# A change to a kernel

A Trainium2 kernel in raw Bass. Each change is traced through the code before it is run; then its result is given, and at the end why.

## The inputs

From the reference program:

~~~python
D_MODEL = 1024
BATCH = 1
SEQ = 256
DEPTH = 1
D_PLE = 256
RWKV_WIDTH = D_MODEL // 2
RWKV_HEAD = 64
RWKV_HEADS = RWKV_WIDTH // RWKV_HEAD
DECAY_LORA = 64
AAA_LORA = 64
GATE_LORA = 128
GN_EPS = RWKV_HEAD * 1e-5
DIFF_WIDTH = D_MODEL // 2
DIFF_HEADS = 4
DIFF_HEAD_DIM = DIFF_WIDTH // DIFF_HEADS // 2
SUBLN_EPS = 1e-5
Q_BLOCK = 128
D_FF = 4 * D_MODEL
NORM_EPS = 1e-6
RWKV_COLS = 3 * RWKV_WIDTH + DECAY_LORA + AAA_LORA + GATE_LORA
ATTN_COLS = 3 * DIFF_WIDTH
GATE_COLS = 2 * D_MODEL
IN_COLS = RWKV_COLS + ATTN_COLS + GATE_COLS
DEPTH_2 = 2
HEAD_DIM = 64
N_HEADS = D_MODEL // HEAD_DIM
D_MIX = N_HEADS * HEAD_DIM
H_A = N_HEADS // 2
H_B = N_HEADS - H_A
H_C = N_HEADS // 2
H_D = N_HEADS - H_C
D_FF_2 = 256 * ((8 * D_MODEL + 3 * 256 - 1) // (3 * 256))
FFN_RES_WEIGHT = 0.5
MOBA_BLOCK = 256
MOBA_TOPK = 3
MOBA_Q_BLOCK = 64
DILATED_BRANCHES = ((128, 1), (512, 4), (2048, 16))
ROPE_THETA = 10000.0
RMS_EPS = 1e-6
N_EVEN = (DEPTH_2 + 1) // 2
def setup_inputs(seed=0):
    out = dict(first_inputs(seed))
    for name, value in second_inputs(seed + 1).items():
        if name != "x":
            out[name + "_2"] = value
    return out
def setup_inputs(seed=0):
    import zlib
    import numpy as np
    out = dict(_drawn_inputs(seed))
    spreads = {}
    factors = {'rwkv_w2': 8.0,
     'rwkv_a0': 3.825,
     'rwkv_a2': 4.428,
     'rwkv_k_k': 7.146,
     'rwkv_k_a': 3.362,
     'rwkv_lnx_w': 3.559,
     'rwkv_lnx_b': 8.0,
     'lam_k1': 2.771,
     'lam_k2': 4.343,
     'norm_ple_g': 8.0,
     'norm_ffn1_2': 4.858,
     'norm_mix_2': 3.583,
     'g_q_b_2': 8.0,
     'g_k_b_2': 8.0,
     'b_f_2': 3.969,
     'g_q_c_2': 8.0,
     'g_k_c_2': 22.07,
     'g_q_d_2': 24.315,
     'g_k_d_2': 23.197,
     'norm_ffn2_2': 5.701}
    for name, (base, spread) in spreads.items():
        noise = np.random.default_rng([zlib.crc32(name.encode()), seed]).standard_normal(out[name].shape)
        drawn = base * np.exp(spread * noise) if base else spread * noise
        out[name] = jnp.asarray(drawn.astype(out[name].dtype))
    for name, factor in factors.items():
        out[name] = (out[name] * factor).astype(out[name].dtype)
    return out
~~~

## The kernel

This version passes the check below. Parts that the changes do not touch are left out, as marked.

~~~python
import math
from contextlib import ExitStack
import numpy as np
import concourse.bass as bass
from concourse import mybir
F = mybir.dt.float32
R = mybir.dt.float32r
ALU = mybir.AluOpType
ACT = mybir.ActivationFunctionType
AX = mybir.AxisListType
S = 256
D = 1024
# ... lines 13 to 17 left out
NRAW = 3
NSPL = 3
PIECE = 2048
FINE = 2
PAIRS = 4
# ... lines 23 to 28 stand in the diff
RWKV_ORDER = (1536, 512, 768, 0, 256, 1024, 1280)
LN_EXP = "natural_log_exp_and_others"
def stream_plan():
    plan = []
    def cols(name, layer, kt, c0, n, w):
        for c in range(c0, c0 + n, w):
            plan.append((name, layer, 0, kt, c, w))
    def deep(name, layer, kt, c0, w=1024):
        per = PIECE // w
        for k in range(0, kt, per):
            plan.append((name, layer, k, per, c0, w))
    def into_x(name, layer, kt, turn=0):
        for k in range(turn, turn + kt - 4, 2):
# ... lines 42 to 63 left out
    for layer in range(2):
# ... lines 65 to 78 left out
    at, n = {}, 0
    for name, w in COLS:
        at[name] = n
# ... lines 82 to 88 left out
    at, n = {}, 0
    for name, w in CONSTS:
        at[name] = (n, w)
# ... lines 92 to 94 left out
    at, n = const_at()
# ... lines 96 to 135 left out
    at, n = {}, 0
    for name, w in SMALL:
        at[name] = (n, w)
        n += w
    return at, n
class Sig:
    def __init__(self, sem):
        self.sem = sem
        self.n = 0
    def add(self):
        self.n += 1
        return self.n
class Named(Sig):
    def __init__(self, sem):
        Sig.__init__(self, sem)
        self.at = {}
# ... lines 152 to 163 left out
def program(nc, ws, xin, pin, colsin, constin, smallin, rowin, out):
    plan = stream_plan()
    CA, NCOL = col_at()
    KA, NK = const_at()
    SA, NS_ = small_at()
    with ExitStack() as ctx:
        def sem(name):
            return ctx.enter_context(nc.semaphore(name))
# ... lines 172 to 177 left out
        raw_in = [sem(f"raw_in{i}") for i in range(NRAW)]
# ... lines 179 to 185 left out
        lo_ready = sem("lo_ready")
        used = Sig(sem("piece_used"))
        full = [sem(f"bank_full{i}") for i in range(8)]
        free = [sem(f"bank_free{i}") for i in range(8)]
        dve_own = sem("dve_own")
        act_own = sem("act_own")
        h_hi = Sig(sem("h_hi"))
        h_lo = Sig(sem("h_lo"))
        x_squared = Sig(sem("x_squared"))
        pool_own = sem("pool_own")
        rstd_ready = Sig(sem("rstd_ready"))
        factors = Sig(sem("token_factors"))
        diag_ready = Sig(sem("diag_ready"))
        c_part = Sig(sem("c_part"))
        c_ready = Sig(sem("c_ready"))
# ... lines 201 to 203 left out
        eye_v = Sig(sem("with_eye"))
        diff_a = Sig(sem("diff_act"))
        diff_v = Sig(sem("diff_dve"))
        gate_a = Sig(sem("gate_act"))
        merge_v = Sig(sem("merge_dve"))
        merge_a = Sig(sem("merge_act"))
# ... lines 210 to 215 stand in the diff
        fin_p = Sig(sem("final_pool"))
        fin_a = Sig(sem("final_act"))
        tab_ready = Sig(sem("rope_tables"))
        qn_a = [Sig(sem(f"qk_act{j}")) for j in range(2)]
        qn_v = [Sig(sem(f"qk_dve{j}")) for j in range(2)]
        fg_a = Sig(sem("forget_act"))
        fg_v = Sig(sem("forget_dve"))
        head_a = Sig(sem("head_act"))
        head_v = Sig(sem("head_dve"))
# ... lines 225 to 233 left out
        raw = [fixed(f"raw{i}", [128, PIECE]) for i in range(NRAW)]
        hi = [fixed(f"hi{i}", [128, PIECE], R) for i in range(NSPL)]
        lo = [fixed(f"lo{i}", [128, PIECE], R) for i in range(NSPL)]
        zeros = lo[NSPL - 1][:, 0:512]
        X = fixed("X", [128, 2, D])
# ... lines 239 to 251 left out
        class Arena:
            def __init__(self, start=0):
                self.p = arena0 + start
            def __call__(self, shape, dt=F):
                size = 4 * int(np.prod(shape[1:]))
                names[0] += 1
                t = at(f"a{names[0]}", shape, dt, self.p)
                self.p += (size + 31) // 32 * 32
                assert self.p <= arena_end, (self.p - arena0, arena_end - arena0)
                return t
            def here(self):
                return self.p - arena0
        banks = [ctx.enter_context(nc.psum_tensor(f"ps{i}", [128, 512], F)) for i in range(8)]
# ... lines 265 to 273 left out
        def cK(name, i):
            o, _ = KA[name]
# ... lines 276 to 279 left out
        by_half = [st[:, 12:13], st[:, 13:14]]
# ... lines 281 to 299 left out
        BT = ar([128, 4, 2, 128])
        KT = ar([128, 4, 2, 128])
# ... lines 302 to 360 left out
        rl = [fa([128, 2, S]) for _ in range(2)]
        pr = fa([128, 2, S])
        pH = fa([128, 2, S], R)
        pL = fa([128, 2, S], R)
        plo = fa([128, 2, D])
        frow = fa([128, D])
        sgt = Arena(0)([128, 2, D])
        ga_ = Arena(0)
        aH = ga_([128, 22, S], R)
        aL = ga_([128, 22, S], R)
        sgm = [ga_([128, 2, S]) for _ in range(2)]
        sgs = [ga_([128, 2, S]) for _ in range(2)]
        ups = [ga_([128, 2, S]) for _ in range(2)]
# ... lines 374 to 379 stand in the diff
        Q = ta([128, 8, S])
        KK = ta([128, 8, S])
        VV = ta([128, 2, D])
        w8s = [[ta([128, 2, 512]) for _ in range(2)] for _ in range(2)]
        gqt, gqst, gkt, gkst = [ta([128, 2, 64]) for _ in range(4)]
        cf0 = ta.here()
        cf = ta([8, 2, S])
        fg_rep = Arena(ta.here())([8, 128])
        wfh = ta([128, 64], R)
        wfl = ta([128, 64], R)
        fgb = ta([128, 384], R)
        selr = ta([128, 16], R)
        Eb = [ta([128, 2, 384]) for _ in range(PAIRS)]
# ... lines 393 to 402 left out
        uses = [0] * 8
# ... lines 404 to 410 left out
        freed = {}
        next_piece = [0]
        asked = {}
        def emit(kind, **fields):
            for eng in [k for k in fields if k in due]:
                cur[0] = max(cur[0], due[eng]) + fields.pop(eng)
                due[eng] = cur[0]
                cur[0] += HANDOVER
            fields["kind"] = kind
            script.append(fields)
            return fields
        def take(scratch=False):
            b = idle_banks.pop(0)
            uses[b] += 1
            fills[b] += not scratch
            cur[0] = max(cur[0], bank_due[b])
            return Slot(b, uses[b], fills[b])
        def give(sl):
            idle_banks.append(sl.b)
            bank_due[sl.b] = cur[0]
# ... lines 431 to 433 left out
        def room(n):
            while len(idle_banks) < n:
                yield None
        def unmet(need):
            if asked.get(id(need[0]), 0) < need[1]:
                asked[id(need[0])] = need[1]
# ... lines 440 to 445 stand in the diff
        def emit_hi(j):
            wanted["hi"].add(j)
            freed_due[j - NSPL] = cur[0]
            emit_wanted()
        def emit_lo(j):
            wanted["lo"].add(j)
            emit_wanted()
# ... lines 453 to 465 stand in the diff
        def lo_next():
            return next_split["lo"] in wanted["lo"] and next_split["lo"] < next_split["hi"]
        def emit_wanted():
# ... lines 469 to 472 left out
        def hi_track():
            while True:
                while not hi_next():
                    yield None
                yield "act", freed_due.get(next_split["hi"] - NSPL, 0.0)
# ... lines 478 to 489 left out
        def cols_step(i, j, u, k, nk, src, slot, needs, wide=False):
# ... lines 491 to 493 left out
            emit("wide" if wide else "cols", pe=FINE * 0.36, i=i, a=j + 128 * u, o=u, k0=k, nk=nk, src=src, slot=slot,
                 opens=k == 0 and (wide or u == 0), closes=k + FINE == nk and (wide or u == 1),
                 need=unmet(needs(k + FINE - 1)))
# ... lines 497 to 571 left out
        def wide_two(jobs, needs):
            i0 = next_piece[0]
            sls = {}
            def out(n):
                evac = jobs[n][4]
# ... lines 577 to 596 left out
        def rows_part(i, b, h, k, kt, per, cut, src, slot, need, opens, closes, uses):
            if src == "h":
                cur[0] = max(cur[0], h_due[b, kt // 4])
            cur[0] = max(cur[0], lo_due[i])
            emit("rows", pe=3 * 0.227, i=i, b=b, c=cut, k=k, kt=kt, per=per, src=src, slot=slot, opens=opens,
                 closes=closes, uses=uses, need=unmet(need))
        def rows_mat(name, layer, kts, c, width, src, needs, evac, holds=False):
# ... lines 604 to 608 left out
            for n in range(np_):
# ... lines 610 to 612 left out
                for b in range(2):
                    for h in range(nh):
                        closes = n == np_ - 1
                        last = (b, h) == (1, nh - 1)
                        for k in range(per):
                            kt = n * per + k
                            rows_part(i, b, h, k, kt, per, 512 * h, src, sl[b, h], needs(kt, b), kt == 0,
                                      kt == kts - 1, last and k == per - 1 and not closes)
                            yield "pe"
                        if last:
                            freed[i] = (full[sl[b, h].b], sl[b, h].f) if closes else (used.sem, used.add())
                            next_piece[0] += 1
                            emit_hi(i + NSPL)
                        if closes:
                            evac(sl[b, h], b, h)
                            if not holds:
                                give(sl[b, h])
# ... lines 630 to 636 stand in the diff
                yield "pe", have(kt)
            yield from room(4)
            sl = {(b, h): take() for b in range(2) for h in range(2)}
            for n in range((kts - 4) // 2):
# ... lines 641 to 659 stand in the diff
                yield from split(i)
                steps = [(b, k) for b in range(2) for k in range(4)]
                if have and h == 0:
                    steps = [(b, k) for k in range(4) for b in range(2)]
                late = 0
                for b, k in steps:
                    kt = (kts - 4 + k + turn) % kts
                    if have:
                        yield from known(kt)
# ... lines 669 to 689 left out
        def rows_by_half(name, layer, src, needs, evac, nm):
            for h in range(2):
                yield from room(2)
                sl = [take(), take()]
                for n in range(2):
# ... lines 695 to 697 left out
                    for b in range(2):
                        for k in range(4):
                            kt = 4 * n + k
# ... lines 701 to 707 left out
                    freed[i] = (full[sl[1].b], sl[1].f) if n else (used.sem, used.add())
# ... lines 709 to 714 left out
        def spread(gen, steps, every=2):
            steps = list(steps)
# ... lines 717 to 723 left out
        xt = {(b, h): (x_in[b][h], 16) for b in range(2) for h in range(2)}
# ... lines 725 to 854 left out
        def x_add(factor):
            def evac(sl, b, h):
# ... lines 857 to 863 left out
        def weave(tracks, fill, pool=(), depth=0):
# ... lines 865 to 872 left out
            def turn(x):
# ... lines 874 to 917 left out
        nm = Norm("norm_mix_g", table=False)
# ... lines 919 to 941 left out
        state = {}
        def have(n):
# ... lines 944 to 976 left out
        def rwkv_keys():
# ... lines 978 to 981 left out
            sums = []
# ... lines 983 to 1254 left out
        def diff():
# ... lines 1256 to 1261 left out
            for h in range(4):
# ... lines 1263 to 1278 left out
                mix_v = diff_v.n
                yield "pe"
                yield from room(1)
                turn = take()
# ... lines 1283 to 1327 left out
        def mixers_fill(nm):
# ... lines 1329 to 1343 left out
            def dq(sl, c, nxt):
                emit("dqk", dve=0.7, slot=sl, n=(c - 1792) // 128)
                if nxt:
                    emit_lo(nxt)
# ... lines 1348 to 1352 left out
                state["dv"] = sl
            yield from rows_mat("w_in", 0, 8, 2816, 512, "h", nm.h_needs, vd)
            state["vd"] = True
# ... lines 1356 to 1362 stand in the diff
                while g == "B" and ("fold", 1) not in state:
                    yield None
                for half in range(2):
# ... lines 1366 to 1369 left out
            def pb(half):
                def evac(sl, b, h):
                    emit("pb", dve=0.7, slot=sl, b=b, half=half, sig=state["sig", "B", half])
                return evac
# ... lines 1374 to 1385 left out
        def pa(half):
            def evac(sl, b, h):
# ... lines 1388 to 1404 left out
        nm = Norm("norm_mlp_g", table=False)
# ... lines 1406 to 1429 left out
        nm = Norm("norm_ple_g", table=False)
        straight(rows_into_x("w_ff2", 0, 32, "s", lambda k, b: (ff_v.sem, f_at[k]), x_add(by_square), nm))
        spread(rows_mat("w_ple", 0, 2, 0, 1024, "p", lambda k, b: (ple_v.sem, p_v), ple), nm.finish(False))
        def ple_gate(sl, b, h):
            emit("ple_gate", slot=sl, b=b, h=h, rstd=gate_nm.rstd, plo=plo_at[b, h], x=xt[b, h], v=ple_v.add())
            xt[b, h] = (ple_v.sem, ple_v.n)
        gate_nm = nm
        nm = FinalNorm("norm_ffn1_2")
        straight(rows_by_half("w_ple_gate", 0, "h", gate_nm.h_needs, ple_gate, nm))
# ... lines 1439 to 1444 stand in the diff
            def up_half(sl, c, u):
                halves["up", c, u] = second_half("up", sl, c, u, at_.get(c // 128 - 4))
            def gate(sl, c, nxt, other):
                sig[c] = emit("gate", slot=sl, other=other, halves=(halves["gate", c, 0], halves["gate", c, 1]), j=(c // 256) % 2, v_g=ff_v.add(), v=ff_a.add())["v"]
                if nxt:
# ... lines 1450 to 1457 stand in the diff
                    lo_due[nxt] = cur[0]
            wg, wu = f"ffn{n}_w_gate_2", f"ffn{n}_w_up_2"
            final = (n, layer) == (1, 0)
            spread(wide_two([(wg, layer, 0, gate_half, gate), (wu, layer, 0, up_half, up)], nm.h_needs), nm.finish())
            for c in range(256, 2816, 256):
                straight(wide_runs(wg, layer, c, nm.h_needs, gate_half, gate))
                straight(wide_runs(wu, layer, c, nm.h_needs, up_half, up))
# ... lines 1465 to 1471 stand in the diff
            known = {}
            todo = []
            over = set()
# ... lines 1475 to 1518 left out
            def normed(part):
# ... lines 1520 to 1525 left out
                def evac(sl, b, h):
# ... lines 1527 to 1554 left out
            def vv(half):
                def evac(sl, b, h):
# ... lines 1557 to 1561 left out
            def turned(qk_, c0, scale, at):
                def evac(sl, c, nxt):
# ... lines 1564 to 1678 left out
        for layer in range(2):
# ... lines 1680 to 1686 left out
        def tensor_program(e):
            def claim(sl):
                if sl.n > 1:
                    e.wait_ge(free[sl.b], sl.n - 1)
# ... lines 1691 to 1697 left out
            def mm3(o, ah, al, bh, bl, start, stop):
                e.matmul(o, ah, bh, start=start, stop=False)
                e.matmul(o, ah, bl, start=False, stop=False)
                return e.matmul(o, al, bh, start=False, stop=stop)
# ... lines 1702 to 1704 left out
            for s in script:
                kind = s["kind"]
                sl = s.get("slot")
                if kind == "first":
                    part = s["part"]
                    wh = hi[0][:, :].rearrange("p (k n) -> p k n", k=8)
                    wl = lo[0][:, :].rearrange("p (k n) -> p k n", k=8)
# ... lines 1712 to 1736 left out
                elif kind == "cols":
                    j = s["i"] % NSPL
                    nk = s["nk"]
                    wh = hi[j][:, :].rearrange("p (k n) -> p k n", k=nk)
                    wl = lo[j][:, :].rearrange("p (k n) -> p k n", k=nk)
                    sh, sl_ = pair[s["src"]]
# ... lines 1743 to 1754 left out
                elif kind == "wide":
                    j = s["i"] % NSPL
                    wh = hi[j][:, :].rearrange("p (k n) -> p k n", k=8)
                    wl = lo[j][:, :].rearrange("p (k n) -> p k n", k=8)
                    if s["opens"]:
                        e.wait_ge(lo_ready, s["i"] + 1)
                        claim(sl)
                    if s["need"]:
                        e.wait_ge(s["need"][0], s["need"][1])
# ... lines 1764 to 1773 left out
                elif kind == "wide_runs":
                    j = s["i"] % NSPL
                    wh = hi[j][:, :].rearrange("p (k n) -> p k n", k=8)
                    wl = lo[j][:, :].rearrange("p (k n) -> p k n", k=8)
# ... lines 1778 to 1791 left out
                    if s["need"]:
                        e.wait_ge(s["need"][0], s["need"][1])
# ... lines 1794 to 1798 left out
                    e.wait_ge(lo_ready, s["i"] + 1)
# ... lines 1800 to 1805 left out
                elif kind == "rows":
                    j = s["i"] % NSPL
                    per = s["per"]
                    wh = hi[j][:, :].rearrange("p (k n) -> p k n", k=per)
                    wl = lo[j][:, :].rearrange("p (k n) -> p k n", k=per)
                    sh, sl_ = pair[s["src"]]
                    if s["k"] == 0:
                        e.wait_ge(lo_ready, s["i"] + 1)
                    if s["opens"]:
                        claim(sl)
                    if s["need"]:
                        e.wait_ge(s["need"][0], s["need"][1])
                    tok = slice(128 * s["b"], 128 * s["b"] + 128)
                    c = slice(s["c"], s["c"] + 512)
                    t = mm3(banks[sl.b][:, :], sh[:, s["kt"], tok], sl_[:, s["kt"], tok], wh[:, s["k"], c], wl[:, s["k"], c],
                            s["opens"], s["closes"])
                    if s["closes"]:
# ... lines 1823 to 1828 stand in the diff
                        e.wait_ge(zeroed, 1)
                        warm(sl, 8, zeros[:, 0:128], zeros)
                        e.wait_ge(ident_in, 16)
                    e.wait_ge(s["x"][0], s["x"][1])
                    for u in range(4):
                        c = 512 * s["h"] + 128 * u
                        t = e.transpose(banks[sl.b][:, 128 * u:128 * u + 128], X[:, s["b"], c:c + 128], ident)
                    t.then_inc(full[sl.b], 1)
                elif kind == "m_turn":
                    claim(sl)
# ... lines 1839 to 1885 left out
                elif kind == "bk_turn":
# ... lines 1887 to 1889 left out
                    src = (BT, KT)[s["n"]]
# ... lines 1891 to 2003 left out
                elif kind == "gn_sum":
                    blk, a, b, g = s["blk"], s["a"], s["b"], s["g"]
                    tok = slice(128 * blk, 128 * blk + 128)
# ... lines 2007 to 2130 left out
        def scalar_program(e):
            own = [0]
            def half(n):
                return slice(64 * n, 64 * n + 64)
            def ready(sl):
                e.wait_ge(full[sl.b], sl.f)
            def read_out(sl):
                e.wait_ge(free[sl.b], sl.n)
            def after_own():
                own[0] += 1
                e.wait_ge(act_own, own[0])
            e.dma_start(const[:, 0:256], constin[:, 0:256]).then_inc(ident_in, 16)
            e.dma_start(cols[:, :], colsin).then_inc(first_in, 16)
            for s in script:
                kind = s["kind"]
                sl = s.get("slot")
                if kind == "hi":
                    j = s["j"]
# ... lines 2149 to 2156 stand in the diff
                    e.copy(hi[0][:, n], raw[0][:, n]).then_inc(first_hi, 1)
                elif kind == "n_part":
                    b, h = s["b"], s["h"]
                    read_out(sl)
                    e.copy(HH[:, 4 * h:4 * h + 4, 128 * b:128 * b + 128], n4[s["n"] % 2]).then_inc(h_hi.sem, 1)
# ... lines 2162 to 2287 left out
                elif kind == "oa_hi":
                    read_out(s["gated"])
                    e.copy(oaH[:, :, 128 * s["blk"]:128 * s["blk"] + 128], m1[s["blk"]]).then_inc(rwkv_a.sem, 1)
# ... lines 2291 to 2299 left out
                elif kind == "d_turned":
                    ready(sl)
                    e.copy(ETs[:, :], banks[sl.b][:, 0:384]).then_inc(free[sl.b], 1)
# ... lines 2303 to 2311 left out
                elif kind == "d_hi":
                    e.wait_ge(diff_v.sem, s["v"])
                    e.copy(obH[:, s["h"], :], oT[:, :]).then_inc(diff_a.sem, 1)
# ... lines 2315 to 2324 left out
                elif kind == "m_turn":
                    b, k = s["b"], 4 * s["half"]
                    ready(sl)
                    e.copy(mH[:, k:k + 4, 128 * b:128 * b + 128], b4(sl)).then_inc(merge_a.sem, 1)
                elif kind == "half":
                    if s["over"]:
                        e.wait_ge(ff_v.sem, s["over"])
                    ready(sl)
                    e.copy(half_to[s["to"]][s["j"]][:, s["u"], :], b2(sl)[:, 1, :]).then_inc(half_a.sem, 1)
                elif kind == "relu":
                    n = s["n"]
                    e.wait_ge(ff_v.sem, s["v_r"])
                    e.copy(sH[:, n:n + 2, :], rl[(n // 2) % 2][:, :, :]).then_inc(ff_a.sem, 1)
                elif kind == "p_split":
                    e.wait_ge(p_in, 16)
                    e.copy(pH[:, :, :], pr[:, :, :]).then_inc(ple_a.sem, 1)
                elif kind == "ple":
                    ready(sl)
                    e.copy(plo[:, s["b"], 512 * s["h"]:512 * s["h"] + 512], banks[sl.b][:, :]).then_inc(free[sl.b], 1)
# ... lines 2344 to 2348 left out
                elif kind == "gate":
                    e.wait_ge(ff_v.sem, s["v_g"])
                    e.activation(sgs[s["j"]][:, :, :], sgm[s["j"]][:, :, :], ACT.Sigmoid).then_inc(ff_a.sem, 1)
                elif kind == "up":
# ... lines 2353 to 2358 stand in the diff
                    for b, x in enumerate(s["slots"]):
                        ready(x)
                        t = e.activation(sqb[:, b, :], banks[x.b][:, :], ACT.Square, scale=rstd[b])
# ... lines 2362 to 2378 left out
                elif kind == "fg_w":
                    e.copy(selr[:, 0:8], K("sel"))
                    e.copy(wfh[:, :], SM("wf")).then_inc(fg_a.sem, 1)
# ... lines 2382 to 2389 left out
                elif kind == "sb_log":
                    E, ET = Eb[s["i"]], ETb[s["i"]]
                    for p, z in enumerate(s["slots"]):
                        ready(z)
                        e.copy(ET[:, p, :], banks[z.b][:, 0:384]).then_inc(free[z.b], 1)
# ... lines 2395 to 2401 left out
                elif kind == "sb_hi":
# ... lines 2403 to 2409 left out
                    e.copy(EH[s["m"] % 2][:, :, :], Eb[s["i"]][:, :, :]).then_inc(head_a.sem, 1)
# ... lines 2411 to 2423 left out
                elif kind == "turn_out":
                    for p, c in enumerate(s["slots"]):
                        ready(c)
                        e.copy(ETb[s["i"]][:, p, :], banks[c.b][:, 0:384]).then_inc(free[c.b], 1)
                elif kind == "o_hi":
                    ready(sl)
                    e.copy(amH[:, s["m"], :], banks[sl.b][:, 0:256]).then_inc(head_a.sem, 1)
        def vector_program(e):
            own = [0]
            def ready(sl):
                e.wait_ge(full[sl.b], sl.f)
            def read_out(sl):
                e.wait_ge(free[sl.b], sl.n)
            def after_own():
                own[0] += 1
                e.wait_ge(dve_own, own[0])
# ... lines 2440 to 2452 left out
            def add_halves(s, to):
                kind, j = s["kind"], s.get("j", s.get("n", 0) // 2 % 2)
                for u, x in enumerate((s["other"], s["slot"])):
                    e.wait_ge(half_a.sem, s["halves"][u])
                    e.tensor_tensor(to[:, u, :], b2(x)[:, 0, :], half_to[kind][j][:, u, :], ALU.add).then_inc(free[x.b], 1)
                read_out(s["other"])
                read_out(s["slot"])
            def lo_part(j):
                n = slice(0 if j else PIECE // 2, PIECE)
                e.wait_ge(hi_ready, j + 1)
                e.tensor_tensor(lo[j % NSPL][:, n], raw[j % NRAW][:, n], hi[j % NSPL][:, n].bitcast(F),
                                ALU.subtract).then_inc(lo_ready, 1)
            strict2 = bc(K("strict").rearrange("p (o n) -> p o n", o=1), 1, 2)
            e.memset(zeros.bitcast(F), 0.0).then_inc(zeroed, 1)
            for s in script:
                kind = s["kind"]
# ... lines 2469 to 2474 stand in the diff
                    e.tensor_tensor(lo[0][:, n], raw[0][:, n], hi[0][:, n].bitcast(F), ALU.subtract).then_inc(first_lo, 1)
                elif kind == "n_part":
                    b, h, n = s["b"], s["h"], s["n"]
# ... lines 2478 to 2484 left out
                elif kind == "n_low":
# ... lines 2486 to 2489 left out
                    e.tensor_tensor(hl, n4[n % 2], hh.bitcast(F), ALU.subtract).then_inc(h_lo.sem, 1)
# ... lines 2491 to 2516 left out
                elif kind == "x_add":
# ... lines 2518 to 2520 left out
                    e.wait_ge(factors.sem, s["at"])
                    ready(sl)
                    e.scalar_tensor_tensor(xb, banks[sl.b][:, :], s["factor"], xb, ALU.mult, ALU.add).then_inc(free[sl.b], 1)
# ... lines 2524 to 2682 left out
                elif kind == "oa_lo":
                    blk = s["blk"]
                    tok = slice(128 * blk, 128 * blk + 128)
# ... lines 2686 to 2737 left out
                elif kind == "d_lo":
                    h = s["h"]
                    e.wait_ge(diff_a.sem, s["v_hi"])
                    e.tensor_tensor(obL[:, h, :], oT[:, :], obH[:, h, :].bitcast(F), ALU.subtract).then_inc(diff_v.sem, 1)
# ... lines 2742 to 2768 left out
                elif kind == "m_turn":
                    b, k = s["b"], 4 * s["half"]
                    out_ = slice(128 * b, 128 * b + 128)
                    e.wait_ge(merge_a.sem, s["v_hi"])
                    e.tensor_tensor(mL[:, k:k + 4, out_], b4(sl), mH[:, k:k + 4, out_].bitcast(F),
                                    ALU.subtract).then_inc(free[sl.b], 1)
                elif kind == "relu":
# ... lines 2776 to 2778 left out
                    e.scalar_tensor_tensor(r[:, :, :], r[:, :, :], 0.0, r[:, :, :], ALU.max, ALU.mult).then_inc(ff_v.sem, 1)
                    e.wait_ge(ff_a.sem, s["v_hi"])
                    e.tensor_tensor(sL[:, n:n + 2, :], r[:, :, :], sH[:, n:n + 2, :].bitcast(F),
                                    ALU.subtract).then_inc(ff_v.sem, 1)
                elif kind == "p_split":
                    e.wait_ge(ple_a.sem, s["v_hi"])
                    e.tensor_tensor(pL[:, :, :], pr[:, :, :], pH[:, :, :].bitcast(F), ALU.subtract).then_inc(ple_v.sem, 1)
                elif kind == "ple_gate":
# ... lines 2787 to 2793 left out
                    e.tensor_tensor(X[:, b, o], X[:, b, o], sgt[:, b, o], ALU.add).then_inc(ple_v.sem, 1)
                elif kind == "gate":
                    a = sgm[s["j"]]
                    add_halves(s, a)
                    e.tensor_tensor(a[:, :, :], a[:, :, :], RB2, ALU.mult).then_inc(ff_v.sem, 1)
                elif kind == "up":
                    m = s["m"]
                    a, g = sgm[s["j"]][:, :, :], sgs[s["j"]][:, :, :]
                    e.wait_ge(ff_a.sem, s["sig"])
                    e.tensor_tensor(a, a, g, ALU.mult).then_inc(dve_own, 1)
# ... lines 2804 to 2811 stand in the diff
                    c_ = K("cos").rearrange("p (b d) -> p b d", b=2)
                    s_ = K("sin").rearrange("p (b d) -> p b d", b=2)
                    for gname, gsname, g, gs in s["tabs"]:
# ... lines 2815 to 2823 left out
                elif kind == "qn_mean":
# ... lines 2825 to 2829 left out
                    e.tensor_reduce(ss[:, 8:16], s3[:, 1, :, :], AX.X, ALU.add).then_inc(dve_own, 1)
# ... lines 2831 to 2862 left out
                elif kind == "fg_w":
                    e.wait_ge(fg_a.sem, s["v_a"])
                    e.tensor_tensor(wfl[:, :], SM("wf"), wfh[:, :].bitcast(F), ALU.subtract).then_inc(fg_v.sem, 1)
# ... lines 2866 to 2871 left out
                elif kind == "fg_sum":
                    z, x = cf[:, 0, :], cf[:, 1, :]
                    e.wait_ge(fg_a.sem, s["v_a"])
                    e.scalar_tensor_tensor(z, z, 0.0, x, ALU.min, ALU.subtract).then_inc(dve_own, 1)
# ... lines 2876 to 2935 left out
                    e.wait_ge(head_a.sem, s["v_hi"])
                    e.tensor_tensor(amL[:, s["m"], :], banks[sl.b][:, 0:256], amH[:, s["m"], :].bitcast(F),
                                    ALU.subtract).then_inc(free[sl.b], 1)
        def gpsimd_program(e):
            own = [0]
# ... lines 2941 to 2972 left out
                    e.wait_ge(fin_v.sem, s["sums"])
# ... lines 2974 to 3027 left out
        def _(e):
            sync_program(e)
        @block.scalar
        def _(e):
            scalar_program(e)
        @block.vector
        def _(e):
            vector_program(e)
        @block.gpsimd
        def _(e):
            gpsimd_program(e)
        @block.tensor
        def _(e):
            tensor_program(e)
def kernel(**inputs):
# ... lines 3043 to 3045 left out
    plan = stream_plan()
    ws = np.empty((len(plan), 128, PIECE), np.float32)
    for i, (name, layer, k0, nk, c0, w) in enumerate(plan):
# ... lines 3049 to 3059 left out
    for n, src in (("gq", "g_q_b_2"), ("gk", "g_k_b_2"), ("gqd", "g_q_d_2"), ("gkd", "g_k_d_2")):
# ... lines 3061 to 3086 left out
~~~

## The check

Each version is built for the chip and then run in the instruction-level simulator with its race detector on. The run must end, and the outputs must be finite and agree with the reference within bounds. A version can fail by a data race, a semaphore race, a deadlock, NaN or inf, wrong values, a read of memory that it has not written, or a refusal by the build. The simulator fills memory that was never written with NaN and refuses most reads of bytes that still belong to an earlier tile. The race detector takes semaphore waits and drains, with what follows from them, as order. Queue order serves between TensorE's matmuls and transposes, except in the row-tile case below; on another engine it does not order a compute instruction's write after an earlier compute instruction's read, whatever the distance. It also counts as data races, when nothing orders them, two engines on one PSUM bank and 32-partition quadrant, reads included; two matmuls from different row tiles of one tiling mode into one bank and quadrant; and two Pool instructions in which different Q7 cores both read or both write the same 16 partitions, the cores being counted from each operand's start partition. A wait on an engine's compute instruction covers its earlier compute instructions. Most reads of SBUF or PSUM bytes last written under another tensor's name are refused, padding included.

## Change 1, to the kernel above

~~~diff
--- before.py
+++ after.py
@@ -23,6 +23,7 @@
 CHUNK = 64
 PART_AT = {"Q0": 0, "Q1": 512, "K0": 1024, "K1": 1536, "V0": 2048, "V1": 2560}
 PARTS = (("Q1", "Q0", "K0", "K1", "V0", "V1"), ("Q1", "K1", "Q0", "V1", "K0", "V0"))
+SEVENS = (1, 3, 5, 7)
 HANDOVER = 0.2
 LEAD = 10.0
 ROOT = 3.0
@@ -210,6 +211,13 @@
         half_a = Sig(sem("half_act"))
         ff_v = Sig(sem("ff_dve"))
         ff_a = Sig(sem("ff_act"))
+        mix_v = Sig(sem("token_sums_dve"))
+        mix_a = Sig(sem("token_sums_act"))
+        wsum_v = Sig(sem("weight_sums_dve"))
+        wsum_a = Sig(sem("weight_sums_act"))
+        wsum_used = Sig(sem("weight_sums_used"))
+        seven_v = Sig(sem("seven_added_dve"))
+        seven_a = Sig(sem("seven_copied_act"))
         ple_a = Sig(sem("ple_act"))
         ple_v = Sig(sem("ple_dve"))
         fin_v = Sig(sem("final_dve"))
@@ -374,6 +382,16 @@
         half_to = {"relu": rl, "gate": sgm, "up": ups}
         SQ = ga_([128, 2, D])
         frow2 = ga_([128, D])
+        sum_ar = Arena(14 * 4096)
+        WL = sum_ar([128, 3, 512], R)
+        WH = sum_ar([128, 3, 512], R)
+        WS = Arena(14 * 4096)([128, 3, 512])
+        mix_ar = Arena(17 * 4096)
+        ML = [mix_ar([128, 4, 128], R) for _ in SEVENS]
+        MH = [mix_ar([128, 4, 128], R) for _ in SEVENS]
+        mix_ar = Arena(17 * 4096)
+        MS = [mix_ar([128, 4, 128]) for _ in SEVENS]
+        sevens = {i: (n // 2 - 1) // 2 for i, (name, _, n, *_) in enumerate(plan) if "_w_down_" in name and n // 2 in SEVENS}
         ta = Arena(0)
         amH = ta([128, 8, S], R)
         amL = ta([128, 8, S], R)
@@ -440,6 +458,7 @@
                 return need
             return None
         weaving = [False]
+        seven_at = {}
         freed_due = {}
         wanted = {"hi": set(), "lo": set()}
         next_split = {"hi": 0, "lo": 0}
@@ -453,13 +472,23 @@
         def split_hi():
             j = next_split["hi"]
             next_split["hi"] += 1
-            emit("hi", act=1.9, j=j, after=freed.get(j - NSPL))
+            sums = None
+            if j in sevens:
+                sums = wsum_v.n + 1
+                emit("w_sums", dve=2.6, j=j, own=[wsum_v.add() for _ in range(3)],
+                     used=sum(n < j for n in sevens))
+            emit("hi", act=1.9, j=j, after=freed.get(j - NSPL), sums=sums)
+            if j in sevens:
+                emit("w_hi", act=1.4, v=wsum_v.n, v_hi=wsum_a.add())
             hi_due[j] = cur[0]
         def split_lo():
             j = next_split["lo"]
             next_split["lo"] += 1
             cur[0] = max(cur[0], hi_due[j])
             emit("lo", dve=2.3, j=j)
+            if j in sevens:
+                emit("w_lo", dve=1.7, v_hi=wsum_a.n, v=wsum_v.add())
+                seven_at[j] = wsum_v.n
             lo_due[j] = cur[0]
         def hi_next():
             return next_split["hi"] in wanted["hi"] and next_split["hi"] < len(plan)
@@ -630,7 +659,29 @@
                         if last:
                             emit_lo(i + NSPL)
                         yield "pe"
-        def rows_into_x(name, layer, kts, src, needs, evac, nm, have=None, turn=0):
+        def seven_piece(i, needs, main, extra, mixed):
+            k = plan[i][2]
+            unit = sevens[i]
+            opens, closes = unit == 0, unit == len(SEVENS) - 1
+            need = {"own": unmet(needs(k + 1, 0)), "mixed": unmet((mix_v.sem, mixed[k])), "sums": unmet((wsum_v.sem, seven_at[i]))}
+            steps = (("7", extra[7]), ("6", extra[6]), ("4", main[1, 0]), ("5", extra[5]), ("3", main[0, 1]), ("1", extra[1]),
+                     ("2", main[0, 0]))
+            for n, (which, sl) in enumerate(steps):
+                apart = which in "1567"
+                emit("seven", i=i, which=which, k=k, unit=unit, slot=sl, opens=apart and opens, closes=apart and closes,
+                     frees=which == "4", uses=which == "2", need=need if n == 0 else {})
+                yield "pe"
+        def sevens_out(extra, factor):
+            x = {key: xt[key] for key in xt}
+            v = [seven_v.add() for _ in range(7)]
+            emit("seven_copy", slot=extra[1], v=seven_a.add())
+            emit("seven_add", slots=extra, x=x, factor=factor, at=factors.n, v=v, copied=seven_a.n)
+            for n in (1, 5, 6, 7):
+                give(extra[n])
+            for b in range(2):
+                for h in range(2):
+                    xt[b, h] = (seven_v.sem, v[-1])
+        def rows_into_x(name, layer, kts, src, needs, evac, nm, have=None, turn=0, mixed=None, factor=None):
             def known(kt):
                 while not have(kt):
                     yield None
@@ -641,19 +692,27 @@
                 piece_check(name, layer, (2 * n + turn) % kts, 0)
                 i = next_piece[0]
                 yield from split(i)
-                for b in range(2):
-                    for h in range(2):
-                        for k in range(2):
-                            kt = (2 * n + k + turn) % kts
-                            if have:
-                                yield from known(kt)
-                            rows_part(i, b, h, k, kt, 2, 512 * h, src, sl[b, h], needs(kt, b), n + k == 0, False,
-                                      (b, h, k) == (1, 1, 1))
-                            yield "pe"
+                if i in sevens:
+                    if sevens[i] == 0:
+                        yield from room(4)
+                        extra = {m: take() for m in (1, 5, 6, 7)}
+                    yield from seven_piece(i, needs, sl, extra, mixed)
+                else:
+                    for b in range(2):
+                        for h in range(2):
+                            for k in range(2):
+                                kt = (2 * n + k + turn) % kts
+                                if have:
+                                    yield from known(kt)
+                                rows_part(i, b, h, k, kt, 2, 512 * h, src, sl[b, h], needs(kt, b), n + k == 0, False,
+                                          (b, h, k) == (1, 1, 1))
+                                yield "pe"
                 freed[i] = (used.sem, used.add())
                 next_piece[0] += 1
                 emit_hi(i + NSPL)
                 emit_lo(i + NSPL)
+                if sevens.get(i) == len(SEVENS) - 1:
+                    sevens_out(extra, factor)
             for h in range(2):
                 piece_check(name, layer, (kts - 4 + turn) % kts, 512 * h)
                 i = next_piece[0]
@@ -1356,7 +1415,8 @@
             def gate_in(g, half):
                 def evac(sl, b, h):
                     emit("gate_in", dve=0.7, slot=sl, g=g, b=b, half=half, rstd=nm.rstd)
-                    state["g" + g, half] = sl
+                    if b:
+                        state["g" + g, half] = sl
                 return evac
             for g, c in (("A", 3328), ("B", 4352)):
                 yield "pe"
@@ -1439,6 +1499,7 @@
         def swiglu(n, layer, nm, nxt_nm):
             at_ = {}
             sig = {}
+            mixed = {}
             halves = {}
             def gate_half(sl, c, u):
                 halves["gate", c, u] = second_half("gate", sl, c, u, at_.get(c // 128 - 4))
@@ -1450,8 +1511,13 @@
                     emit_lo(nxt)
             def up(sl, c, nxt, other):
                 m = c // 128
+                unit = SEVENS.index(m // 2) if m // 2 in SEVENS else None
+                mix = None
+                if unit is not None:
+                    mix = (unit, [mix_v.add() for _ in range(3)], mix_a.add())
+                    mixed[m] = mix_v.add()
                 emit("up", slot=sl, other=other, halves=(halves["up", c, 0], halves["up", c, 1]), j=(c // 256) % 2, m=m, sig=sig[c], v_u=ff_v.add(), v_hi=ff_a.add(), v=ff_v.add(),
-                     lo=nxt)
+                     lo=nxt, mix=mix)
                 at_[m] = at_[m + 1] = ff_v.n
                 if nxt:
                     next_split["lo"] = nxt + 1
@@ -1465,7 +1531,7 @@
                 if final and c == 1024:
                     nm.move()
             straight(rows_into_x(f"ffn{n}_w_down_2", layer, 22, "a", lambda k, b: (ff_v.sem, at_[k]), x_add(by_half),
-                                 nxt_nm))
+                                 nxt_nm, mixed=mixed, factor=by_half))
         def attention(layer, nm, nxt_nm):
             wn = ("w_in_ab_2", "w_in_cd_2")[layer]
             q_at, k_at, v_at, m_at = {}, {}, {}, {}
@@ -1823,6 +1889,38 @@
                         t.then_inc(full[sl.b], 1)
                     elif s["uses"]:
                         t.then_inc(used.sem, 1)
+                elif kind == "seven":
+                    j = s["i"] % NSPL
+                    if s["opens"]:
+                        claim(sl)
+                    if s["need"]:
+                        e.wait_ge(lo_ready, s["i"] + 1)
+                        for who in ("own", "mixed", "sums"):
+                            if s["need"][who]:
+                                e.wait_ge(s["need"][who][0], s["need"][who][1])
+                    k, which = s["k"], s["which"]
+                    tok = [slice(128 * b, 128 * b + 128) for b in range(2)]
+                    blocks = {"11": slice(0, 512), "5": slice(512, 1024), "21": slice(1024, 1536), "22": slice(1536, 2048)}
+                    mh, ml = MH[s["unit"]], ML[s["unit"]]
+                    if which in "124":
+                        kt, t_ = {"1": (k, tok[0]), "2": (k + 1, tok[0]), "4": (k + 1, tok[1])}[which]
+                        ah, al = aH[:, kt, t_], aL[:, kt, t_]
+                    else:
+                        n = "5673".index(which)
+                        ah, al = mh[:, n, :], ml[:, n, :]
+                    if which in "674":
+                        n = "674".index(which)
+                        wh, wl = WH[:, n, :], WL[:, n, :]
+                    else:
+                        o = blocks[{"1": "11", "2": "21", "3": "22", "5": "5"}[which]]
+                        wh, wl = hi[j][:, o], lo[j][:, o]
+                    t = mm3(banks[sl.b][:, :], ah, al, wh, wl, s["opens"], s["closes"])
+                    if s["closes"]:
+                        t.then_inc(full[sl.b], 1)
+                    if s["frees"]:
+                        t.then_inc(wsum_used.sem, 1)
+                    elif s["uses"]:
+                        t.then_inc(used.sem, 1)
                 elif kind == "n_part":
                     claim(sl)
                     if s["n"] == 1:
@@ -2149,8 +2247,16 @@
                     e.wait_ge(raw_in[j % NRAW], 16 * (j // NRAW + 1))
                     if s["after"]:
                         e.wait_ge(s["after"][0], s["after"][1])
+                    if s["sums"]:
+                        e.wait_ge(wsum_v.sem, s["sums"])
                     n = slice(0 if j else PIECE // 2, PIECE)
                     e.copy(hi[j % NSPL][:, n], raw[j % NRAW][:, n]).then_inc(hi_ready, 1)
+                elif kind == "w_hi":
+                    e.wait_ge(wsum_v.sem, s["v"])
+                    e.copy(WH[:, :, :], WS[:, :, :]).then_inc(wsum_a.sem, 1)
+                elif kind == "seven_copy":
+                    ready(sl)
+                    e.copy(WS[:, 0, :], banks[sl.b][:, :]).then_inc(seven_a.sem, 1)
                 elif kind == "first_hi":
                     n = slice(0, PIECE // 2)
                     e.wait_ge(first_raw, 16)
@@ -2353,6 +2459,10 @@
                     m = s["m"]
                     e.wait_ge(ff_v.sem, s["v_u"])
                     e.copy(aH[:, m:m + 2, :], sgm[s["j"]][:, :, :]).then_inc(ff_a.sem, 1)
+                    if s["mix"]:
+                        unit, v, _ = s["mix"]
+                        e.wait_ge(mix_v.sem, v[2])
+                        e.copy(MH[unit][:, :, :], MS[unit][:, :, :]).then_inc(mix_a.sem, 1)
                 elif kind == "qn_sq":
                     sqb = w8s[s["j"]][0]
                     e.wait_ge(rstd_ready.sem, s["rstd"])
@@ -2469,6 +2579,53 @@
                 sl = s.get("slot")
                 if kind == "lo":
                     lo_part(s["j"])
+                elif kind == "w_sums":
+                    w = raw[s["j"] % NRAW][:, :].rearrange("p (q n) -> p q n", q=4)
+                    e.wait_ge(raw_in[s["j"] % NRAW], 16 * (s["j"] // NRAW + 1))
+                    if s["used"]:
+                        e.wait_ge(wsum_used.sem, s["used"])
+                    e.tensor_tensor(WS[:, 1, :], w[:, 3, :], w[:, 1, :], ALU.subtract)
+                    e.tensor_tensor(w[:, 1, :], w[:, 1, :], w[:, 0, :], ALU.subtract).then_inc(wsum_v.sem, 1)
+                    e.wait_ge(wsum_v.sem, s["own"][0])
+                    e.tensor_tensor(WS[:, 0, :], w[:, 3, :], w[:, 1, :], ALU.subtract).then_inc(wsum_v.sem, 1)
+                    e.wait_ge(wsum_v.sem, s["own"][1])
+                    e.tensor_tensor(WS[:, 2, :], w[:, 2, :], WS[:, 0, :], ALU.subtract).then_inc(wsum_v.sem, 1)
+                elif kind == "w_lo":
+                    e.wait_ge(wsum_a.sem, s["v_hi"])
+                    e.tensor_tensor(WL[:, :, :], WS[:, :, :], WH[:, :, :].bitcast(F), ALU.subtract).then_inc(wsum_v.sem, 1)
+                elif kind == "seven_add":
+                    one, five, six, seven = (s["slots"][n] for n in (1, 5, 6, 7))
+                    f, v, x = s["factor"], s["v"], s["x"]
+                    copy, u, w = (WS[:, n, :] for n in range(3))
+                    to = {(b, h): X[:, b, 512 * h:512 * h + 512] for b in range(2) for h in range(2)}
+                    e.wait_ge(factors.sem, s["at"])
+                    for b in range(2):
+                        for h in range(2):
+                            e.wait_ge(x[b, h][0], x[b, h][1])
+                    e.wait_ge(seven_a.sem, s["copied"])
+                    e.scalar_tensor_tensor(to[0, 0], copy, f[0], to[0, 0], ALU.mult, ALU.add)
+                    ready(six)
+                    e.tensor_tensor(u, banks[six.b][:, :], copy, ALU.add).then_inc(seven_v.sem, 1)
+                    ready(five)
+                    t = e.scalar_tensor_tensor(to[0, 1], banks[five.b][:, :], f[0], to[0, 1], ALU.mult, ALU.add)
+                    t.then_inc(seven_v.sem, 1)
+                    ready(seven)
+                    e.wait_ge(seven_v.sem, v[0])
+                    e.tensor_tensor(w, banks[seven.b][:, :], u, ALU.add).then_inc(seven_v.sem, 1)
+                    t = e.scalar_tensor_tensor(to[1, 1], banks[five.b][:, :], f[1], to[1, 1], ALU.mult, ALU.add)
+                    t.then_inc(seven_v.sem, 1)
+                    e.wait_ge(seven_v.sem, v[1])
+                    t = e.scalar_tensor_tensor(to[0, 1], u, f[0], to[0, 1], ALU.mult, ALU.add)
+                    t.then_inc(seven_v.sem, 1)
+                    e.wait_ge(seven_v.sem, v[2])
+                    t = e.scalar_tensor_tensor(to[1, 0], w, f[1], to[1, 0], ALU.mult, ALU.add)
+                    t.then_inc(seven_v.sem, 1)
+                    e.wait_ge(seven_v.sem, v[3])
+                    t = e.scalar_tensor_tensor(to[1, 1], w, f[1], to[1, 1], ALU.mult, ALU.add)
+                    t.then_inc(seven_v.sem, 1)
+                    e.wait_ge(seven_v.sem, v[6])
+                    for sl_ in (one, five, six, seven):
+                        e.sem_inc(free[sl_.b], 1)
                 elif kind == "first_lo":
                     n = slice(0, PIECE // 2)
                     e.wait_ge(first_hi, 1)
@@ -2804,8 +2961,21 @@
                     after_own()
                     add_halves(s, g)
                     e.tensor_tensor(a, a, g, ALU.mult).then_inc(ff_v.sem, 1)
+                    if s["mix"]:
+                        unit, v, v_hi = s["mix"]
+                        z = MS[unit]
+                        e.wait_ge(ff_v.sem, s["v_u"])
+                        e.tensor_tensor(z[:, 2, :], a[:, 0, 0:128], a[:, 0, 128:256], ALU.subtract)
+                        e.tensor_tensor(z[:, 0, :], a[:, 0, 128:256], a[:, 1, 128:256], ALU.add).then_inc(mix_v.sem, 1)
+                        e.wait_ge(mix_v.sem, v[0])
+                        e.tensor_tensor(z[:, 1, :], z[:, 0, :], a[:, 0, 0:128], ALU.subtract).then_inc(mix_v.sem, 1)
+                        e.wait_ge(mix_v.sem, v[1])
+                        e.tensor_tensor(z[:, 3, :], a[:, 1, 0:128], z[:, 1, :], ALU.subtract).then_inc(mix_v.sem, 1)
                     if s["lo"] and s["lo"] < len(plan):
                         lo_part(s["lo"])
+                    if s["mix"]:
+                        e.wait_ge(mix_a.sem, v_hi)
+                        e.tensor_tensor(ML[unit][:, :, :], z[:, :, :], MH[unit][:, :, :].bitcast(F), ALU.subtract).then_inc(mix_v.sem, 1)
                     e.wait_ge(ff_a.sem, s["v_hi"])
                     e.tensor_tensor(aL[:, m:m + 2, :], a, aH[:, m:m + 2, :].bitcast(F), ALU.subtract).then_inc(ff_v.sem, 1)
                 elif kind == "rope":
~~~

### Trace

1. The diff, hunk by hunk.
   - Constants: `SEVENS = (1, 3, 5, 7)`.
   - Semaphores: seven new ones for token sums, weight sums, weight-sum use and the seven-product adds.
   - Arena: `WL`, `WH` from 14*4096; `WS` over `WL`; `ML`, `MH` from 17*4096; `MS` over `ML`; the map `sevens`.
   - `seven_at` is added.
   - `split_hi`/`split_lo`: emit `w_sums`, `w_hi`, `w_lo`.
   - `seven_piece`, `sevens_out`, and `rows_into_x` with four extra banks.
   - `gate_in`: the state is set only for b = 1.
   - `swiglu`: `mix` counts and `mixed`.
   - Tensor: the `seven` kind.
   - Scalar: the wait on `sums`, `w_hi`, `seven_copy`, the `MH` copy.
   - Vector: `w_sums`, `w_lo`, `seven_add`, the `mix` part of `up`.

2. Arena. `aH` and `aL` take 22*256*4 = 22528 bytes each, 45056 together. `sgm`, `sgs`, `ups` take 4096 each, which ends at 57344 = 14*4096. `SQ` ends at 65536 and `frow2` at 69632 = 17*4096. `WL` is 57344..63488 and `WH` 63488..69632, so together they lie on `SQ` and `frow2`. `ML` is 69632..77824 and `MH` 77824..86016. The users of `SQ` and `frow2` are in left-out lines, so that overlap is not decided here.

3. Names of aliased tensors. Is `WL` read after a write as `WS`? `w_lo` reads `WS` and writes `WL` over the same elements; PE reads `WL` only after `wsum_v` reaches `seven_at[j]`. `seven_copy` then writes `WS[:, 0, :]`, which is read as `WS`. `MS` and `ML` follow the same pattern. Closed.

4. Algebra. The quarters of a piece are B11, B12, B21, B22. `w[:, 1, :]` becomes T1 = B12-B11, `WS1` = B22-B12 = T3, `WS0` = B22-T1 = T2, `WS2` = B21-T2 = -T4. Tokens: z0 = A21+A22, z1 = z0-A11, z2 = A11-A21, z3 = A12-z1. The indices `"5673"` and `"674"` pick these correctly. Main banks get P2 in [0,0], P3 in [0,1] and -P4 in [1,0]. The adds give C00 += P1, C01 += P5+P1+P6, C10 += P1+P6+P7, C11 += P5+P1+P6+P7. This is Winograd's form, with the signs right.

5. Which pieces. The first nine down pieces run k = 0, 2, ..., 16; the sevens are k = 2, 6, 10, 14, units 0..3. `mixed` has keys m = 2, 6, 10, 14. With D0 the first down piece, the last `up` is piece D0-1 and its `nxt` is D0+2 (k = 4, not a seven). The last `gate` is D0-2 with `nxt` = D0+1, which goes through `emit_lo` and so emits `w_lo`. Does `up` bypass `w_lo` for a seven? No, closed by that parity.

6. Piece D0+1, `w_sums`, vector engine. After waiting for `raw_in` it issues:
   - `e.tensor_tensor(WS[:, 1, :], w[:, 3, :], w[:, 1, :], ALU.subtract)`, with no increment;
   - `e.tensor_tensor(w[:, 1, :], w[:, 1, :], w[:, 0, :], ALU.subtract).then_inc(wsum_v.sem, 1)`.

   The first reads `raw[j % NRAW]` elements 512..1023. The second writes those same elements. Is there a wait or drain between them? None; the next wait is `e.wait_ge(wsum_v.sem, s["own"][0])`, after the second. The check says that queue order outside TensorE does not order a write after an earlier read, whatever the distance. The Trainium skill's VectorE page says that the DRAIN between ops is a start-to-start gap and not a data-visibility fence. A later semaphore covers the first op only for instructions that wait on it, and the overwriting instruction waits on nothing after the read. This write-after-read is unordered on every schedule.

7. The rest of `w_sums`. The third op reads the new `w1` after `own[0]`, the fourth reads `WS0` after `own[1]`. `hi` waits for `sums` = the first count, after which the raw piece is final. The reload of raw follows the usual lo chain, not touched. `w_lo` writes over `WS` after `wsum_a`, which follows `own[2]`. Only the first pair is open.

8. Reuse across sevens. `w_sums` of piece D0+3 waits `wsum_used` >= 1 beyond the earlier total, raised by step "4" of D0+1. The step order is 7, 6, 4, so 4 is the last reader of `WH`/`WL`. D0+1 needs `w_lo` of D0+1, placed earlier on the vector queue. No cycle.

9. PE `seven`. The first step waits lo, own, mixed and sums. Opening products claim a bank in unit 0 and close in unit 3. The `uses` step is "2", last of the piece, so `used` comes after all reads of hi and lo. Main 4 and extra 4 make all eight banks; whether another bank is held then is in left-out lines.

10. `seven_add`. The counts are v0 u, v1 C01, v2 w, v3 C11, v4 C01, v5 C10, v6 C11. u is read after v0, the second add into C01 waits v1, `w` is read after v2, the second add into C11 waits v3, and the frees follow v6. `seven_copy` overwrites `WL` after P1's `full`, which PE raises after step "4". Closed.

11. The `mix` part of `up`. z0 and z2 read `a` after `v_u`; z1 waits v[0], z3 waits v[1]; ACT copies after v[2]; `ML` overwrites `MS` after `v_hi`. Nothing writes `a` in between. The existing line pair `after_own()` and `add_halves(s, g)` puts a wait between the read of `g` and its overwrite, which `w_sums` lacks for `w1`. `gate_in` only delays the state entry until b = 1. No fault seen.

12. Weighing. The arithmetic, the piece choice and the cross-engine handshakes hold on the printed lines. The overlap with `SQ`/`frow2` and the bank supply stay unseen. The certain fault is in `w_sums`: the in-place write of raw quarter 1 behind an unsignalled read of it, met at the first seven piece of the first SwiGLU. The values would probably come out right, but the race detector should report it. The forecast is a data race on `raw`.

Verdict before the run: it fails with a data race (chance of passing: 12 in 100).

### Result

The version passed the check. It also gave the right result on a Trainium2 chip.

## Why change 1 passed

A near version failed with a data race:

~~~text
PsumBankConflict: PSUM bank conflict (core 0): DVE READ(ps6) and the earlier Activation READ(ps6) both use PSUM bank 6, partitions 0-31, and nothing orders them: the earlier instruction is Activation instruction #414 and engine DVE is only synchronized with Activation instructions through #413.
Prior Instruction I-1648 : ACT TensorCopy wait:S[bank_full6]>=37 out=[dt.float32@a71_137_set:[[1536, 128], [1, 512]]] in=[dt.float32@ps6_set:[[512, 128], [1, 512]]]  update:S[seven_copied_act]++1
[cut]
~~~

From that version to this one:

~~~diff
--- before.py
+++ after.py
@@ -2603,7 +2603,6 @@
                         for h in range(2):
                             e.wait_ge(x[b, h][0], x[b, h][1])
-                    ready(one)
-                    e.scalar_tensor_tensor(to[0, 0], banks[one.b][:, :], f[0], to[0, 0], ALU.mult, ALU.add)
                     e.wait_ge(seven_a.sem, s["copied"])
+                    e.scalar_tensor_tensor(to[0, 0], copy, f[0], to[0, 0], ALU.mult, ALU.add)
                     ready(six)
                     e.tensor_tensor(u, banks[six.b][:, :], copy, ALU.add).then_inc(seven_v.sem, 1)
~~~

The delicate place is P1's bank in `seven_add`. Scalar copies it out in `seven_copy`, and four output blocks need P1. The check's bank rule counts two engines on one bank and quadrant, reads included. The Trainium skill's PSUM page states the same and reports wrong data from colliding reads.

The near version had vector run `ready(one)` and read `banks[one.b]` before `e.wait_ge(seven_a.sem, s["copied"])`. For that bank both engines waited only on the same `full`. The message fits: I-1648 is the scalar copy of ps6 that increments `seven_copied_act`. It is Activation #414, and DVE is synchronized only through #413. The DVE read is cut from the message, but the removed `to[0, 0]` line is the only vector read of that bank in `seven_add`.

Here the wait comes first and `to[0, 0]` reads `copy` in SBUF, so scalar alone reads that bank. Vector raises its `free` after `v[6]`, with `copied` already awaited.

The pair in `w_sums` also passed. Its second instruction reads `w[:, 1, :]` itself before overwriting it. Whether that is why the checker reports nothing is not shown. For the chip, the VectorE page says that the next op does not start until the pipe empties, but adds that an op which is not held starts earlier, so the page does not settle this pair. The right result on the chip is one observation; a version with other timing is not run.

The trace in hindsight. Step 6 went wrong. It called the pair ending in `e.tensor_tensor(w[:, 1, :], w[:, 1, :], w[:, 0, :], ALU.subtract)` unordered on every schedule and certain to be reported. The check's wording supports that, but the result contradicts the certain report for this pair. The step used the page's DRAIN warning, which concerns read-after-write, for a write after a read. That warning does not show that this pair fails. The same page's sentence about the pipe emptying does not show that it is safe either, because an op that is not held starts earlier. Step 12 repeated the false step by calling the fault certain. The step also never weighed that the second op is itself a reader of those bytes.

Step 10 closed `seven_add` on counts and on the reuse of `WS`, without asking which engines read P1's bank. The printed `seven_copy` and the `wait_ge` on `copied` before `copy` is used would have closed it. Step 11's comparison with `after_own()` proves nothing: there `g` is a pure overwrite by a later op. The byte sums, signs, `v` counts and piece parities recount correctly. The trace named no second fault.

To carry over. When a PSUM result is copied out by one engine and also used by another, check that the second engine waits for the copy, even if both only read. For an in-place VectorE op behind an unsignalled read of the same bytes, do not carry over the skill's read-after-write warning as a certain fault.
